# A change to a kernel

A Trainium2 kernel in raw Bass. Each change is traced through the code before it is run; then its result is given, and at the end why.

## The inputs

From the reference program:

~~~python
D_MODEL = 1024
BATCH = 1
SEQ = 512
DEPTH = 2
HEAD_DIM = 64
N_NSA_HEADS = 4
N_SSD_HEADS = 8
N_FOX_HEADS = 4
D_NSA = N_NSA_HEADS * HEAD_DIM
D_SSD = N_SSD_HEADS * HEAD_DIM
D_FOX = N_FOX_HEADS * HEAD_DIM
D_MIX = D_NSA + D_SSD + D_FOX
NSA_N_KV_TENSORS = 6
NSA_CMP_BLOCK = 32
NSA_CMP_STRIDE = 16
NSA_SLC_BLOCK = 64
NSA_TOP_N = 16
NSA_WINDOW = 512
NSA_Q_BLOCK = 64
SSD_GROUPS = 2
SSD_D_STATE = 64
SSD_CONV = 4
SSD_CHUNK = 128
SSD_CONV_DIM = D_SSD + 2 * SSD_GROUPS * SSD_D_STATE
FOX_Q_BLOCK = 128
D_FF = 2816
N_EXPERTS = 8
TOP_K = 2
MOE_BLOCK = 128
N_DENSE = (DEPTH + 1) // 2
N_MOE = DEPTH // 2
RMS_EPS = 1e-6
IN_SIZES = (D_NSA, NSA_N_KV_TENSORS * HEAD_DIM, 3 * N_NSA_HEADS,
            D_SSD, SSD_CONV_DIM, N_SSD_HEADS,
            D_FOX, D_FOX, D_FOX, N_FOX_HEADS)
D_IN = sum(IN_SIZES)
kernel_name = 'hybrid_nsa_ssd_fox_moe_block'
~~~

The reference program's inputs, by name, type and shape:

~~~text
x: float32 [1, 512, 1024]
attn_norm: float32 [2, 1024]
w_in: float32 [2, 1024, 2712]
nsa_q_norm: float32 [2, 64]
nsa_k_norm: float32 [2, 64]
nsa_cmp_pe_k: float32 [2, 32, 64]
nsa_cmp_pe_v: float32 [2, 32, 64]
nsa_cmp_w_k: float32 [2, 2048, 64]
nsa_cmp_w_v: float32 [2, 2048, 64]
ssd_conv_w: float32 [2, 4, 768]
ssd_conv_b: float32 [2, 768]
ssd_dt_bias: float32 [2, 8]
ssd_a_log: float32 [2, 8]
ssd_d: float32 [2, 8]
ssd_norm: float32 [2, 512]
fox_q_norm: float32 [2, 64]
fox_k_norm: float32 [2, 64]
fox_f_bias: float32 [2, 4]
w_out: float32 [2, 1024, 1024]
ffn_norm: float32 [2, 1024]
ffn_w1: float32 [1, 1024, 2816]
ffn_w3: float32 [1, 1024, 2816]
ffn_w2: float32 [1, 2816, 1024]
moe_router: float32 [1, 1024, 8]
moe_w1: float32 [1, 8, 1024, 2816]
moe_w3: float32 [1, 8, 1024, 2816]
moe_w2: float32 [1, 8, 2816, 1024]
~~~

## The kernel

This version passes the check below. Parts that the changes do not touch are left out, as marked.

~~~python
import concourse.bass as bass
from concourse import mybir
from concourse.alu_op_type import AluOpType as ALU
F32 = mybir.dt.float32
F32R = mybir.dt.float32r
BF16 = mybir.dt.bfloat16
I32 = mybir.dt.int32
ACT = mybir.ActivationFunctionType
AX = mybir.AxisListType
P = 128
DEPTH = 2
SEQ = 512
DM = 1024
NT = SEQ // P
KT = DM // P
HD = 64
NQ = 4
NF = 4
NS = 8
# ... lines 20 to 22 left out
CMP_BLK, CMP_STRIDE = 32, 16
NC = (SEQ - CMP_BLK) // CMP_STRIDE + 1
# ... lines 25 to 28 left out
C_Q, C_KV, C_G, C_Z, C_XBC, C_DT = 0, 256, 640, 652, 1164, 1932
N_XBC = 768
N_TOK = D_IN - N_XBC
# ... lines 32 to 36 left out
W_IN = [(C_XBC, 384, True, 0), (C_XBC + 384, 384, True, 3),
        (C_DT, 390, False, O_DT), (C_DT + 390, 390, False, O_DT + 390),
        (0, 388, False, 0), (388, 388, False, 388), (776, 388, False, 776)]
NW_IN = len(W_IN)
WO_N = 256
NW_OUT = DM // WO_N
WBUF = 392
XM = N_XBC // P
# ... lines 45 to 54 left out
START = 1
# ... lines 56 to 61 stand in the diff
                  moe_w2, out, depth=DEPTH, do_ffn=True):
    top = [nc.sbuf_base + (-nc.sbuf_base) % 32]
    def place(name, shape, dtype=F32, at=None):
        size = mybir.dt.size(dtype)
        for n in shape[1:]:
            size *= n
        size += -size % 32
        start = top[0] if at is None else at
        if at is None:
            top[0] += size
        else:
            region_end[0] = max(region_end[0], start + size)
        return nc.alloc_sbuf_tensor_at("b_" + name, shape, dtype, offset=start), start + size
    region_end = [0]
    def fixed(name, shape, dtype=F32):
        return place(name, shape, dtype)[0]
    ident = fixed("ident", [P, P])
# ... lines 79 to 81 left out
    ident_b = fixed("ident_b", [P, P], BF16)
    causal_b = fixed("causal_b", [P, P], BF16)
    causal_tb = fixed("causal_tb", [P, P], BF16)
    cmp_b = fixed("cmp_b", [P, NT, 32], BF16)
# ... lines 86 to 92 left out
    base_p = fixed("base_p", [P, NE, 2])
# ... lines 94 to 100 stand in the diff
    g_row = fixed("g_row", [P, DM])
    ssd_g = fixed("ssd_g", [P, 512])
# ... lines 103 to 109 stand in the diff
    rs_f = fixed("rs_f", [P, NT, 8])
# ... lines 111 to 119 left out
    acs = fixed("acs", [P, NT, NS])
    to_end = fixed("to_end", [P, NT, NS])
    e_acs = fixed("e_acs", [P, NT, NS])
# ... lines 123 to 130 stand in the diff
    coef = fixed("coef", [P, NQ, 3])
    ss_y = fixed("ss_y", [P, NT])
    rs_y = fixed("rs_y", [P, NT])
# ... lines 134 to 155 left out
    XH, o = place("XH", [P, NT, DM], at=base)
    proj, o2 = place("proj", [P, NT, N_TOK], at=o)
    h_tok, _ = place("h_tok", [P, NT, DM], at=o)
    x_new, _ = place("x_new", [P, NT, DM], at=o)
    hT_hi, o3 = place("hT_hi", [P, KT, SEQ], F32R, at=o2)
    hT_lo, o4 = place("hT_lo", [P, KT, SEQ], F32R, at=o3)
    w_raw, o5 = place("w_raw", [P, 2, KT, WBUF], at=o4)
    w_hi, o6 = place("w_hi", [P, 2, KT, WBUF], F32R, at=o5)
# ... lines 164 to 182 stand in the diff
    decay, b4 = place("decay", [P, NS, P], at=b3)
    xdt, b5 = place("xdt", [P, 512], at=b4)
    xdtd, b6 = place("xdtd", [P, 512], at=b5)
# ... lines 186 to 197 stand in the diff
    p_cmp, c9 = place("p_cmp", [P, NQ, 32], at=c8)
    pT_cmp, c10 = place("pT_cmp", [NC, NQ, P], at=c9)
# ... lines 200 to 222 left out
    bank = [nc.alloc_psum_tensor(f"bank{n}", [P, 512], F32) for n in range(8)]
    h_rows = nc.dram_tensor("h_rows", (SEQ, DM), F32).ap()
    slot_rows = nc.dram_tensor("slot_rows", (SLOTS + NB * P, 2), I32).ap()
    mix_sems = []
    def sem(name):
        mix_sems.append(nc.alloc_semaphore(name))
        return mix_sems[-1]
# ... lines 230 to 232 left out
    (grow_loaded, params_loaded, wcmp_loaded, router_loaded, stored) = map(
        sem, ("grow_loaded", "params_loaded", "wcmp_loaded", "router_loaded", "stored"))
    (cols_t, cols_ready, x_squared, ms_ready, rs_ready, h_ready, xt_done, xt_hi, xt_lo, w_hi_done, w_lo_done,
     unit_done, proj_out, conv_done, silu_done) = map(sem, (
         "cols_t", "cols_ready", "x_squared", "ms_ready", "rs_ready", "h_ready", "xt_done", "xt_hi", "xt_lo",
         "w_hi_done", "w_lo_done", "unit_done", "proj_out", "conv_done", "silu_done"))
    (soft_in, soft_exp, soft_ln, soft_done, head_sq, head_ms, head_rs, fox_ready, nsa_ready, sums_done, acs_ready,
     decays_ready, z_ready, tr_done, tr_out) = map(sem, (
         "soft_in", "soft_exp", "soft_ln", "soft_done", "head_sq", "head_ms", "head_rs", "fox_ready", "nsa_ready",
         "sums_done", "acs_ready", "decays_ready", "z_ready", "tr_done", "tr_out"))
    (u_ready, xdt_ready, ssd_scores, ssd_diff, ssd_exp, ssd_m, ssd_y, ssd_new, state_ready, y_gated, y_squared, y_ms,
     y_rs) = map(sem, (
         "u_ready", "xdt_ready", "ssd_scores", "ssd_diff", "ssd_exp", "ssd_m", "ssd_y", "ssd_new", "state_ready",
         "y_gated", "y_squared", "y_ms", "y_rs"))
    (scores_done, max_ready, exp_done, pT_done, pT_out_act, pT_out_dve, o_done, o_read) = map(sem, (
        "scores_done", "max_ready", "exp_done", "pT_done", "pT_out_act", "pT_out_dve", "o_done", "o_read"))
    (pe_added, kc_done, kc_ms, kc_rs, kc_ready, kcT_done, kcT_out, c_scores, c_shift, c_exp, c_prob, cT_done, cT_out,
     c_out, gate_exp, mixed) = map(sem, (
         "pe_added", "kc_done", "kc_ms", "kc_rs", "kc_ready", "kcT_done", "kcT_out", "c_scores", "c_shift", "c_exp",
         "c_prob", "cT_done", "cT_out", "c_out", "gate_exp", "mixed"))
    (res_added, logits_done, routed, ranks_done, dest_ready, gate_diff, gate_e2, dve_step, pe_step,
# ... lines 254 to 259 stand in the diff
    silu_out = [sem(f"silu_out{b}") for b in range(NB)]
    gu_ready = [sem(f"gu_ready{b}") for b in range(NB)]
    gT_done, gT_hi_done, gT_lo_done = sem("gT_done"), sem("gT_hi_done"), sem("gT_lo_done")
# ... lines 263 to 265 left out
    def keep(name):
        return nc.alloc_semaphore(name)
    clearing, pool_past = keep("clearing"), keep("pool_past")
    setup_done, setup_dve, layer_done, layer_go = keep("setup_done"), keep("setup_dve"), keep("layer_done"), keep("layer_go")
    scattered, slots_loaded, x_gathered, y_added = (keep("scattered"), keep("slots_loaded"), keep("x_gathered"),
                                                    keep("y_added"))
    units = []
    for j, (_, w, channels, off) in enumerate(W_IN):
# ... lines 274 to 277 left out
    att += [(NT + i, i, h, 4 + br, C_KV + HD * (3 + 2 * br), 256 * br + HD * h)
            for i in range(NT) for h in range(NQ) for br in range(2)]
# ... lines 280 to 285 stand in the diff
    def x_rows(t, src):
        return src[t * P:(t + 1) * P, :]
    def bc(ap, *shape):
        return ap.to_broadcast([P, *shape])
    w_in_v = w_in.rearrange("l (k p) n -> p (l k) n", p=P)
    w_out_v = w_out.rearrange("l (k p) n -> p (l k) n", p=P)
# ... lines 292 to 305 left out
    def _(sp):
# ... lines 307 to 328 left out
        with sp.Fori(0, depth) as layer:
            load_x(layer, XH, x_loaded)
            sp.dma_start(g_row[:], attn_norm[bass.ds(layer, 1), :].partition_broadcast(P)).then_inc(grow_loaded, 16)
            for j, (col, w, _, _) in enumerate(W_IN):
# ... lines 333 to 336 left out
                if j == 0:
                    small = [
# ... lines 339 to 349 left out
                        (prow[:, 24:28], fox_f_bias[bass.ds(layer, 1), :].partition_broadcast(P)),
# ... lines 351 to 356 stand in the diff
                    sp.dma_start(slot_v, empty_slot[:]).then_inc(router_loaded, 16)
            sp.wait_ge(unit_done, len(units))
            sp.dma_start(wcT[0:HD], w_ck_v[:, bass.ds(layer * CMP_BLK, CMP_BLK), :]).then_inc(wcmp_loaded, 16)
            sp.dma_start(wcT[HD:P], w_cv_v[:, bass.ds(layer * CMP_BLK, CMP_BLK), :]).then_inc(wcmp_loaded, 16)
            sp.wait_ge(h_ready, NT)
# ... lines 362 to 371 stand in the diff
# ... lines 372 to 404 left out
    def _(pool):
        def step(ins, count=[0]):
# ... lines 407 to 420 left out
        for dst, fill in ((cmp_b, NEG), (cmp_01, 0.0)):
# ... lines 422 to 445 left out
        for half in range(HALVES):
# ... lines 447 to 453 stand in the diff
            def link(ins):
                n_step[0] += 1
                ins.then_inc(pool_step, 1)
                pool.wait_ge(pool_step, n_step[0])
            def power(dst, src, n, wait, count, done, rows=P):
                pool.wait_ge(wait, count)
                nc.gpsimd.tensor_tensor(dst, src, minus_half[0:rows, 0:n], ALU.pow).then_inc(done, 1)
# ... lines 461 to 466 left out
            pool.wait_ge(proj_out, unit_of[5][-1] + 1)
            nc.gpsimd.tensor_tensor(sq_n[:, :, 0:256], proj[:, :, 0:256], proj[:, :, 0:256], ALU.mult)
            kvw = proj[:, :, C_KV + 128:C_KV + 384].rearrange("p t (a b) -> p t a b", a=2)[:, :, :, 0:HD]
# ... lines 470 to 475 stand in the diff
# ... lines 476 to 484 left out
                if c:
                    pool.wait_ge(ssd_y, c)
                    pool.wait_ge(y_gated, c)
                link(nc.gpsimd.tensor_tensor(v(xdt), xs_c, bc(dt_t[:, c, :].unsqueeze(2), NS, HD), ALU.mult))
# ... lines 489 to 496 stand in the diff
# ... lines 497 to 541 left out
    def _(pe):
        mm, tr = nc.tensor.matmul, nc.tensor.transpose
# ... lines 544 to 548 left out
        with pe.Fori(0, depth) as layer:
            n_xt, n_step = [0], [0]
            def finish(ins):
                n_step[0] += 1
                ins.then_inc(pe_step, 1)
                pe.wait_ge(pe_step, n_step[0])
            def transpose_tokens(src, read=xt_lo):
                for k in range(KT):
# ... lines 557 to 562 left out
# ... lines 563 to 569 stand in the diff
                s = j % 2
                if u == unit_of[j][0]:
                    pe.wait_ge(w_lo_done, j + 1)
# ... lines 573 to 586 left out
            mm(bank[6][:, 32:64], ones[:], dta[:].rearrange("p t h -> p (t h)"), start=True, stop=True)
# ... lines 588 to 615 stand in the diff
# ... lines 616 to 635 left out
                if c < NT - 1:
                    for g in range(2):
                        gp = slice(g * HD, (g + 1) * HD)
# ... lines 639 to 644 stand in the diff
                for h in range(NS):
# ... lines 646 to 679 stand in the diff
                pe.wait_ge(pT_out_act if by_act[u] else pT_out_dve, nth_out[u])
                if u == first_of[g] and g >= 2:
                    pe.wait_ge(o_read, g - 1)
                for j in range(i + 1):
                    last = mm(bank[6 + g % 2][:, place_:place_ + HD], probT[:, u % 2, tile[j]],
                              proj[:, j, vcol:vcol + HD], start=j == 0, stop=j == i)
# ... lines 686 to 725 stand in the diff
# ... lines 726 to 851 left out
    def _(act):
        fn = nc.scalar.activation
        act.wait_ge(setup_done, 1)
        with act.Fori(0, depth) as layer:
            n_xt = [0]
            def heads(dst):
                for k in range(KT):
                    n = n_xt[0]
                    act.wait_ge(xt_done, n + 1)
                    fn(dst[:, k, :], bank[n % 2][:], ACT.Copy).then_inc(xt_hi, 1)
                    n_xt[0] += 1
            def split_hi(j):
# ... lines 864 to 866 left out
                if NW_IN <= j < NW_IN + 2:
                    act.wait_ge(mixed, 9)
                elif j >= NW_IN + 2:
# ... lines 870 to 876 stand in the diff
                    act.wait_ge(unit_done, u + 1)
# ... lines 878 to 891 left out
            for m in range(XM):
                act.wait_ge(conv_done, m + 1)
                fn(xcT[:, m, :], xcT[:, m, :], ACT.Silu).then_inc(silu_done, 1)
            move_units(2)
# ... lines 896 to 902 stand in the diff
            act.wait_ge(soft_exp, 2)
            fn(e12[:], e12[:], ACT.Ln, bias=1.0).then_inc(soft_ln, 1)
            move_units(4)
# ... lines 906 to 943 stand in the diff
                if c:
# ... lines 945 to 966 stand in the diff
                        act.wait_ge(o_done, v - 1)
# ... lines 968 to 984 stand in the diff
                act.wait_ge(res_added, (NW_OUT - 1) * NT + t + 1)
                fn(XH[:, t, :], x_new[:, t, :], ACT.Square, accum_out=ss_x[:, t:t + 1]).then_inc(x_squared, 1)
# ... lines 987 to 1075 left out
    def _(dve):
        tt, ts, stt = nc.vector.tensor_tensor, nc.vector.tensor_scalar, nc.vector.scalar_tensor_tensor
        copy, total = nc.vector.tensor_copy, nc.vector.tensor_reduce
        dve.wait_ge(setup_done, 1)
        with dve.Fori(0, depth) as layer:
            n_step, n_xt = [0], [0]
            def link(ins):
                n_step[0] += 1
                ins.then_inc(dve_step, 1)
                dve.wait_ge(dve_step, n_step[0])
            def mean(ss, n, done):
                ts(ss, ss, 1.0 / n, EPS, ALU.mult, ALU.add).then_inc(done, 1)
            def remainders():
                for k in range(KT):
                    n = n_xt[0]
                    dve.wait_ge(xt_hi, n + 1)
                    tt(hT_lo[:, k, :], bank[n % 2][:], hT_hi[:, k, :].bitcast(F32), ALU.subtract).then_inc(xt_lo, 1)
                    n_xt[0] += 1
            def split_lo(j):
# ... lines 1095 to 1101 stand in the diff
                for tap in range(3, -1, -1):
# ... lines 1103 to 1120 left out
            remainders()
# ... lines 1122 to 1129 stand in the diff
                conv(m)
            split_lo(3)
# ... lines 1132 to 1138 stand in the diff
            stt(g12[:, :, 0:8], dt_t[:], -1.0, dt_t[:], ALU.mult, ALU.min)
            stt(g12[:, :, 8:12], logf[:], -1.0, logf[:], ALU.mult, ALU.min).then_inc(soft_in, 1)
# ... lines 1141 to 1151 left out
            tt(logf_before[:, 3, :], logf_before[:, 2, :], logf[:, 2, :], ALU.add).then_inc(soft_done, 1)
# ... lines 1153 to 1173 stand in the diff
                   bc(rs_n[:, t, 0:4].unsqueeze(2), 4, HD), ALU.mult)
            for n in range(2):
# ... lines 1176 to 1183 stand in the diff
                    dve.wait_ge(ssd_y, c)
# ... lines 1185 to 1217 left out
                else:
# ... lines 1219 to 1246 stand in the diff
                b = bank[6 + g % 2]
# ... lines 1248 to 1264 left out
                    last = tt(XH[:, i, 0:256], o_acc[:], o_part[:], ALU.add)
# ... lines 1266 to 1279 stand in the diff
                        dve.wait_ge(o_done, v - 1)
# ... lines 1281 to 1304 stand in the diff
                    dve.wait_ge(unit_done, len(units) + v + 1)
# ... lines 1306 to 1460 left out
def kernel(**inputs):
# ... lines 1462 to 1467 left out
    for name in _INS:
# ... lines 1469 to 1472 left out
        args.append(nc.dram_tensor(f"in_{name}_dram", a.shape, _mybir.dt.from_np(a.dtype), kind="ExternalInput").ap())
    args.append(nc.dram_tensor("out_0_dram", (SEQ, DM), _mybir.dt.float32, kind="ExternalOutput").ap())
# ... lines 1475 to 1477 left out
~~~

## The check

Each version is built for the chip and then run in the instruction-level simulator with its race detector on. The run must end, and the outputs must be finite and agree with the reference within bounds. A version can fail by a data race, a semaphore race, a deadlock, NaN or inf, wrong values, a read of memory that it has not written, or a refusal by the build. The simulator fills memory that was never written with NaN and refuses most reads of bytes that still belong to an earlier tile.

## Change 1, to the kernel above

~~~diff
--- before.py
+++ after.py
@@ -56,6 +56,8 @@
 SLOTS = NE * SEQ
 R_CW, R_CB, R_QN, R_KN, R_QF, R_KF, R_PE = 0, 24, 30, 31, 32, 33, 34
 NR = R_PE + CMP_BLK
+N_PARAMS = 14
+NCR = 2 * NF + 2
 def build_program(nc, x, attn_norm, w_in, nsa_q_norm, nsa_k_norm, pe_k, pe_v, w_ck, w_cv,
                   conv_w, conv_b, dt_bias, a_log, ssd_d, ssd_norm, fox_q_norm, fox_k_norm,
                   fox_f_bias, w_out, ffn_norm, ffn_w1, ffn_w3, ffn_w2, router, moe_w1, moe_w3,
@@ -94,7 +96,7 @@
     seg = fixed("seg", [P, 3, NSEG])
     seg_i = fixed("seg_i", [P, 2, NSEG], I32)
     seg_before = fixed("seg_before", [P, NSEG, NSEG])
-    minus_half = fixed("minus_half", [P, 64])
+    minus_half = fixed("minus_half", [P, 32])
     is_moe = fixed("is_moe", [P, 1])
     is_dense = fixed("is_dense", [P, 1])
     empty_slot = fixed("empty_slot", [P, SLOTS // P + NB, 2], I32)
@@ -103,7 +105,7 @@
     prow = fixed("prow", [P, 28])
     stack = fixed("stack", [NR, P])
     cols = fixed("cols", [P, NR])
-    qcol = fixed("qcol", [66, 2])
+    qcol = fixed("qcol", [P, 2])
     ss_x = fixed("ss_x", [P, NT])
     rs_x = fixed("rs_x", [P, NT])
     ss_f = fixed("ss_f", [P, NT, 8])
@@ -123,8 +125,9 @@
     e_end = fixed("e_end", [P, NT, NS])
     e_tot = fixed("e_tot", [P, NT, NS])
     gate_e = fixed("gate_e", [P, NT, 12])
-    neg_max = fixed("neg_max", [P, 2, 8])
-    sums = fixed("sums", [P, 2, 8])
+    neg_max = fixed("neg_max", [P, 8])
+    c_t = fixed("c_t", [P, NT, NF])
+    c_hi = fixed("c_hi", [P, NT, NF], F32R)
     sum_f = fixed("sum_f", [P, NT, NF])
     sum_n = fixed("sum_n", [P, NT, NQ, 3])
     neg_max_c = fixed("neg_max_c", [P, NQ])
@@ -164,19 +167,23 @@
     w_lo, o7 = place("w_lo", [P, 2, KT, WBUF], F32R, at=o6)
     xbcT, o8 = place("xbcT", [P, XM, SEQ + 4], at=o7)
     xcT, o9 = place("xcT", [P, XM, SEQ], at=o8)
-    qa, o10 = place("qa", [P, NT, NF, 66], at=o9)
-    ka, o11 = place("ka", [P, NT, NF, 66], at=o10)
+    qa, o10 = place("qa", [P, NT, NF, HD], at=o9)
+    ka, o11 = place("ka", [P, NT, NF, HD], at=o10)
     qn, o12 = place("qn", [P, NT, 6, HD], at=o11)
     assert o12 <= nc.sbuf_usable_end, (o12, nc.sbuf_usable_end)
     sq_f = XH[:, :, 0:512]
     sq_n = XH[:, :, 512:896]
-    qT_f, a1 = place("qT_f", [66, NF, SEQ], at=o5)
-    kT_f, a2 = place("kT_f", [66, NF, SEQ], at=a1)
-    qT_n, a3 = place("qT_n", [HD, 6, SEQ], at=a2)
-    wcT, a4 = place("wcT", [P, CMP_BLK, HD], at=a3)
-    prob, a5 = place("prob", [P, 2, SEQ], at=a4)
-    probT, a6 = place("probT", [P, 2, SEQ], at=a5)
-    assert a6 <= o7, (a6, o7)
+    q_f, a1 = place("q_f", [P, NF, SEQ], F32R, at=o5)
+    kh_f, a2 = place("kh_f", [P, NF, SEQ], F32R, at=a1)
+    kl_f, a3 = place("kl_f", [P, NF, SEQ], F32R, at=a2)
+    q_n, a4 = place("q_n", [P, NQ, SEQ], F32R, at=a3)
+    kh_n, a5 = place("kh_n", [P, 2, SEQ], F32R, at=a4)
+    kl_n, a6 = place("kl_n", [P, 2, SEQ], F32R, at=a5)
+    wcT, a7 = place("wcT", [P, CMP_BLK, HD], at=a6)
+    assert a7 <= o7, (a7, o7)
+    wo_raw, d1 = place("wo_raw", [P, 2, KT, WO_N], at=o4)
+    c_k, d2 = place("c_k", [P, NF, SEQ], F32R, at=d1)
+    assert d2 <= o5, (d2, o5)
     xs_tok, b1 = place("xs_tok", [P, NT, 512], at=o2)
     b_tok, b2 = place("b_tok", [P, NT, P], at=b1)
     u_dta, b3 = place("u_dta", [P, NS, P], at=b2)
@@ -186,12 +193,17 @@
     xs_d, b7 = place("xs_d", [P, 512], at=b6)
     state, b8 = place("state", [P, 256], at=b7)
     kvT, b9 = place("kvT", [P, SEQ], at=b8)
-    assert b9 <= o4, (b9, o4)
+    y_sq, b10 = place("y_sq", [P, 512], at=b9)
+    c_q, b11 = place("c_q", [P, SEQ], F32R, at=b10)
+    c_src, b12 = place("c_src", [P, NT, 1 + NF, NCR], at=b11)
+    assert b12 <= o4, (b12, o4)
+    prob, e1 = place("prob", [P, 3, SEQ], at=o2)
+    probT, e2 = place("probT", [P, 2, SEQ], at=e1)
     kv_pe, c1 = place("kv_pe", [P, 2, CMP_BLK, CMP_STRIDE], at=o7)
     kc_n, c2 = place("kc_n", [NC, HD], at=c1)
     kc_sq, c3 = place("kc_sq", [NC, HD], at=c2)
     vc, c4 = place("vc", [NC, HD], at=c3)
-    kcT, c5 = place("kcT", [HD, NC], at=c4)
+    kcT, c5 = place("kcT", [P, 2, NC + 1], F32R, at=c4)
     ss_c, c6 = place("ss_c", [NC, 1], at=c5)
     rs_c, c7 = place("rs_c", [NC, 1], at=c6)
     y_t, c8 = place("y_t", [P, 512], at=c7)
@@ -254,6 +266,7 @@
      pool_step) = map(sem, (
          "res_added", "logits_done", "routed", "ranks_done", "dest_ready", "gate_diff", "gate_e2", "dve_step",
          "pe_step", "pool_step"))
+    tr_lo, c_ready, c_set, kcT_lo = sem("tr_lo"), sem("c_ready"), sem("c_set"), sem("kcT_lo")
     f_loaded = [sem(f"f_loaded{s}") for s in range(2)]
     f_hi, f_lo, f_used2 = sem("f_hi"), sem("f_lo"), sem("f_used2")
     h13_done = [sem(f"h13_done{b}") for b in range(NB)]
@@ -280,6 +293,7 @@
     NU = len(att)
     by_act = [i in (1, 2) for _, i, *_ in att]
     nth_out = [sum(by_act[:u + 1]) if by_act[u] else u + 1 - sum(by_act[:u + 1]) for u in range(NU)]
+    s_bank = (0, 1, 5)
     last_of = [max(u for u in range(NU) if att[u][0] == g) for g in range(2 * NT)]
     first_of = [min(u for u in range(NU) if att[u][0] == g) for g in range(2 * NT)]
     z_col = slice(C_Z, C_Z + 512)
@@ -351,6 +365,7 @@
                         (ssd_g[:], ssd_norm[bass.ds(layer, 1), :].partition_broadcast(P)),
                         (router_sb[:], router.rearrange("l (k p) n -> p (l k) n", p=P)),
                     ]
+                    assert len(small) == N_PARAMS
                     sp.wait_ge(setup_done, 1)
                     for dst, src in small:
                         sp.dma_start(dst, src).then_inc(params_loaded, 16)
@@ -362,10 +377,10 @@
             sp.dma_start(g_row[:], ffn_norm[bass.ds(layer, 1), :].partition_broadcast(P)).then_inc(grow_loaded, 16)
             for n in range(NW_OUT):
                 j = NW_IN + n
-                sp.wait_ge(w_lo_done, j - 1)
-                sp.dma_start(w_raw[:, j % 2, :, 0:WO_N], w_out_v[:, bass.ds(layer * KT, KT), n * WO_N:(n + 1) * WO_N]
+                sp.wait_ge(w_lo_done, max(j - 1, NW_IN))
+                sp.dma_start(wo_raw[:, j % 2], w_out_v[:, bass.ds(layer * KT, KT), n * WO_N:(n + 1) * WO_N]
                              ).then_inc(wraw_loaded[j % 2], 16)
-                if n == 0:
+                if n == 1:
                     sp.wait_ge(mixed, 9)
                     load_x(layer, x_new, x_again)
             sp.wait_ge(res_added, NW_OUT * NT)
@@ -447,7 +462,7 @@
             nc.gpsimd.memset(base_p[:, :, half], float(half * NB * P))
         step(nc.gpsimd.tensor_scalar(e0[:], iota_e[:], 0.0, None, ALU.is_equal))
         nc.gpsimd.nop().then_inc(setup_done, 1)
-        pool.dma_start(h_rows[0:P, 0:64], minus_half[:]).then_inc(y_added, 16)
+        pool.dma_start(h_rows[0:P, 0:32], minus_half[:]).then_inc(y_added, 16)
         pool.wait_ge(y_added, 16)
         with pool.Fori(0, depth) as layer:
             n_step = [0]
@@ -470,6 +485,16 @@
             nc.gpsimd.tensor_tensor(sq_n[:, :, 256:384].rearrange("p t (a b) -> p t a b", a=2), kvw, kvw,
                                     ALU.mult).then_inc(head_sq, 1)
             power(rs_n[:].rearrange("p t h -> p (t h)"), ss_n[:].rearrange("p t h -> p (t h)"), 24, head_ms, 2, head_rs)
+            pool.wait_ge(unit_done, len(units))
+            nc.gpsimd.memset(c_src[:, :, 0, 2 * NF:NCR], 1.0)
+            link(nc.gpsimd.memset(c_src[:, :, 1:1 + NF, 0:2 * NF], 0.0))
+            for h in range(NF):
+                for at in (h, NF + h):
+                    nc.gpsimd.memset(c_src[:, :, 1 + h, at:at + 1], 1.0)
+            nc.gpsimd.memset(c_q[:].bitcast(F32), 0.0)
+            pool.wait_ge(w_lo_done, NW_IN)
+            nc.gpsimd.memset(c_k[:].bitcast(F32), 0.0)
+            nc.gpsimd.memset(kcT[:, :, NC:NC + 1].bitcast(F32), 0.0).then_inc(c_set, 1)
             for c in range(NT):
                 xs_c = xs_tok[:, c, :].rearrange("p (h d) -> p h d", h=NS)
                 def v(t):
@@ -489,8 +514,8 @@
                 nc.gpsimd.tensor_tensor(v(xdtd), v(xdt), bc(e_end[:, c, :].unsqueeze(2), NS, HD), ALU.mult)
                 nc.gpsimd.tensor_tensor(v(xs_d), xs_c, bc(prow[:, 16:24].unsqueeze(2), NS, HD), ALU.mult
                                         ).then_inc(xdt_ready, 1)
+            power(rs_c[:], ss_c[:], 1, kc_ms, 1, kc_rs, NC)
             power(rs_y[:], ss_y[:], NT, y_ms, 1, y_rs)
-            power(rs_c[:], ss_c[:], 1, kc_ms, 1, kc_rs, NC)
             power(rs_x[:], ss_x[:], NT, ms_ready, 2, rs_ready)
             pool.wait_ge(router_loaded, 16)
             pool.wait_ge(dest_ready, 1)
@@ -563,7 +588,7 @@
                     n_xt[0] += 1
             pe.wait_ge(h_ready, NT)
             transpose_tokens(h_tok)
-            pe.wait_ge(params_loaded, 14 * 16)
+            pe.wait_ge(params_loaded, N_PARAMS * 16)
             tr(bank[7][:, 0:NR], stack[:], ident[0:NR, 0:NR]).then_inc(cols_t, 1)
             pe.wait_ge(xt_lo, KT)
             for u, (j, m, channels, off, w) in enumerate(units):
@@ -588,28 +613,38 @@
             mm(bank[6][:, 64:80], upper[:], logf[:].rearrange("p t h -> p (t h)"), start=True, stop=False)
             mm(bank[6][:, 64:80], ones[:], logf_before[:].rearrange("p t h -> p (t h)"), start=False, stop=True
                ).then_inc(sums_done, 1)
-            pe.wait_ge(silu_done, XM)
-            n_tr = [0]
-            def one_transpose(parts):
+            n_tr, n_lo = [0], [0]
+            read_by = []
+            def one_transpose(parts, with_lo=False):
                 n = n_tr[0]
-                if n >= 2:
-                    pe.wait_ge(tr_out, n - 1)
-                for dst, src, rows in parts(bank[n % 2]):
+                if n >= 4:
+                    pe.wait_ge(*read_by[n - 4])
+                elif n == 2:
+                    pe.wait_ge(proj_out, len(units))
+                for dst, src, rows in parts(bank[n % 4]):
                     last = tr(dst, src, ident[0:rows, 0:rows])
                 last.then_inc(tr_done, 1)
                 n_tr[0] += 1
+                n_lo[0] += with_lo
+                read_by.append((tr_lo, n_lo[0]) if with_lo else (tr_out, n_tr[0]))
             tile = [slice(t * P, (t + 1) * P) for t in range(NT)]
+            pe.wait_ge(silu_done, XM)
             for c in range(NT):
                 one_transpose(lambda b: [(b[:, tile[m]], xcT[:, m, tile[c]], P) for m in range(4)])
             one_transpose(lambda b: [(b[:, tile[c]], xcT[:, 4, tile[c]], P) for c in range(NT)])
             pe.wait_ge(fox_ready, 1)
             for h in range(NF):
                 for src in (qa, ka):
-                    one_transpose(lambda b: [(b[0:66, tile[t]], src[:, t, h, :], P) for t in range(NT)])
+                    one_transpose(lambda b: [(b[0:HD, tile[t]], src[:, t, h, :], P) for t in range(NT)], True)
             pe.wait_ge(nsa_ready, 1)
             for h in range(6):
-                one_transpose(lambda b: [(b[0:HD, tile[t]], qn[:, t, h, :], P) for t in range(NT)])
+                one_transpose(lambda b: [(b[0:HD, tile[t]], qn[:, t, h, :], P) for t in range(NT)], True)
             one_transpose(lambda b: [(b[:, tile[t]], proj[:, t, C_KV:C_KV + P], P) for t in range(NT)])
+            pe.wait_ge(c_ready, 1)
+            for n in range(1 + NF):
+                one_transpose(lambda b: [(b[0:NCR, tile[t]], c_src[:, t, n, :], P) for t in range(NT)])
+            for sem_, count in read_by[-4:]:
+                pe.wait_ge(sem_, count)
             for c in range(NT):
                 pe.wait_ge(u_ready, c + 1)
                 if c:
@@ -639,6 +674,18 @@
                         last = mm(bank[7][gp, 0:256], b_tok[:, c, gp], xdtd[:, g * 256:(g + 1) * 256],
                                   start=True, stop=True)
                     last.then_inc(ssd_new, 1)
+                if c == 0:
+                    pe.wait_ge(pe_added, 2)
+                    pe.wait_ge(wcmp_loaded, 32)
+                    pe.wait_ge(tr_out, len(read_by))
+                for j in range(c * CMP_BLK // NT, (c + 1) * CMP_BLK // NT):
+                    for kv in range(2):
+                        rows = slice(kv * HD, (kv + 1) * HD)
+                        late = j // CMP_STRIDE
+                        last = mm(bank[kv][0:NC, 0:HD], kv_pe[rows, late, late:late + NC, j % CMP_STRIDE],
+                                  wcT[rows, j, :], start=j == 0, stop=j == CMP_BLK - 1)
+                if c == NT - 1:
+                    last.then_inc(kc_done, 1)
                 pe.wait_ge(ssd_m, c + 1)
                 if c:
                     pe.wait_ge(y_gated, c)
@@ -646,34 +693,25 @@
                     last = mm(bank[6][:, h * HD:(h + 1) * HD], decay[:, h, :], xdt[:, h * HD:(h + 1) * HD],
                               start=True, stop=True)
                 last.then_inc(ssd_y, 1)
+            pe.wait_ge(tr_out, len(read_by))
+            pe.wait_ge(tr_lo, 14)
+            pe.wait_ge(kc_ms, 1)
             pe.wait_ge(y_gated, NT)
-            pe.wait_ge(pe_added, 2)
-            pe.wait_ge(wcmp_loaded, 32)
-            for kv in range(2):
-                rows = slice(kv * HD, (kv + 1) * HD)
-                for j in range(CMP_BLK):
-                    late = j // CMP_STRIDE
-                    last = mm(bank[4][0:NC, kv * HD:(kv + 1) * HD],
-                              kv_pe[rows, late, late:late + NC, j % CMP_STRIDE], wcT[rows, j, :],
-                              start=j == 0, stop=j == CMP_BLK - 1)
-                if kv == 0:
-                    finish(last)
-            last.then_inc(kc_done, 1)
-            pe.wait_ge(kc_ready, 1)
-            tr(bank[5][0:HD, 0:NC], kc_n[:], ident[0:NC, 0:NC]).then_inc(kcT_done, 1)
-            pe.wait_ge(tr_out, 20)
             def scores(u):
                 g, i, h, keys, _, _ = att[u]
                 n = (i + 1) * P
-                b = bank[u % 2]
-                q_, k_ = (qT_f[:, h, tile[i]], kT_f[:, h, 0:n]) if keys is None else (
-                    qT_n[:, h, tile[i]], qT_n[:, keys, 0:n])
-                mm(b[:, 0:n], q_, k_, start=True, stop=False)
+                b = bank[s_bank[u % 3]]
+                q_, kh, kl = (q_f[:, h], kh_f[:, h], kl_f[:, h]) if keys is None else (
+                    q_n[:, h], kh_n[:, keys - 4], kl_n[:, keys - 4])
+                mm(b[:, 0:n], q_[:, tile[i]], kh[:, 0:n], start=True, stop=False)
+                mm(b[:, 0:n], q_[:, tile[i]], kl[:, 0:n], start=False, stop=False)
+                if keys is None:
+                    mm(b[:, 0:n], c_q[:, tile[i]], c_k[:, h, 0:n], start=False, stop=False)
                 mm(b[:, n - P:n], ident_b[:], causal_b[:], start=False, stop=True).then_inc(scores_done, 1)
             def turn(u):
                 pe.wait_ge(exp_done, u + 1)
                 for j in range(att[u][1] + 1):
-                    last = tr(bank[2 + u % 2][:, tile[j]], prob[:, u % 2, tile[j]], ident[:])
+                    last = tr(bank[2 + u % 2][:, tile[j]], prob[:, u % 3, tile[j]], ident[:])
                 last.then_inc(pT_done, 1)
             def weigh(u):
                 g, i, h, _, vcol, place_ = att[u]
@@ -686,40 +724,42 @@
                 last.then_inc(o_done, 1)
             def cmp_scores(i):
                 if i == 0:
-                    pe.wait_ge(kcT_out, 1)
+                    pe.wait_ge(kcT_lo, 1)
                 else:
-                    pe.wait_ge(c_shift, i)
+                    pe.wait_ge(o_read, NT + i)
                 for h in range(NQ):
-                    o_ = bank[5][:, 32 * h:32 * h + NC]
-                    mm(o_, qT_n[:, h, tile[i]], kcT[:], start=True, stop=False)
-                    last = mm(o_, ident_b[:], cmp_b[:, i, 0:NC], start=False, stop=True)
+                    o_ = bank[4][:, 256 + 32 * h:256 + 32 * (h + 1)]
+                    mm(o_, q_n[:, h, tile[i]], kcT[:, 0, :], start=True, stop=False)
+                    mm(o_, q_n[:, h, tile[i]], kcT[:, 1, :], start=False, stop=False)
+                    last = mm(o_, ident_b[:], cmp_b[:, i, :], start=False, stop=True)
                 last.then_inc(c_scores, 1)
             def cmp_turn(i):
                 pe.wait_ge(c_prob, i + 1)
                 for h in range(NQ):
-                    last = tr(bank[5][0:NC, tile[h]], p_cmp[:, h, 0:NC], ident[:])
+                    last = tr(bank[4][0:NC, tile[h]], p_cmp[:, h, 0:NC], ident[:])
                 last.then_inc(cT_done, 1)
             def cmp_weigh(i):
                 pe.wait_ge(cT_out, i + 1)
-                if i:
-                    pe.wait_ge(o_read, NT + i)
                 for h in range(NQ):
                     last = mm(bank[4][:, h * HD:(h + 1) * HD], pT_cmp[:, h, :], vc[:], start=True, stop=True)
                 last.then_inc(c_out, 1)
-            for u in range(NU + 2):
+            for u in range(NU + 4):
                 if u < NU:
                     scores(u)
-                if 1 <= u <= NU:
-                    turn(u - 1)
-                if u >= 2:
-                    weigh(u - 2)
+                if 2 <= u < NU + 2:
+                    turn(u - 2)
+                if u == 6:
+                    pe.wait_ge(kc_ready, 1)
+                    tr(bank[4][0:HD, 0:NC], kc_n[:], ident[0:NC, 0:NC]).then_inc(kcT_done, 1)
+                if 3 <= u < NU + 3:
+                    weigh(u - 3)
                 for i in range(NT):
                     at = u - first_of[NT + i]
-                    if at == 0:
+                    if at == 4:
                         cmp_scores(i)
-                    if at == 4:
+                    if at == 8:
                         cmp_turn(i)
-                    if at == 6:
+                    if at == 10:
                         cmp_weigh(i)
             pe.wait_ge(mixed, 9)
             transpose_tokens(XH)
@@ -870,7 +910,8 @@
                     act.wait_ge(unit_done, len(units) + (j - NW_IN - 1) * NT)
                 elif j >= 2:
                     act.wait_ge(unit_done, unit_of[j - 2][-1] + 1)
-                fn(w_hi[:, s, :, 0:w], w_raw[:, s, :, 0:w], ACT.Copy).then_inc(w_hi_done, 1)
+                src = w_raw[:, s, :, 0:w] if j < NW_IN else wo_raw[:, s]
+                fn(w_hi[:, s, :, 0:w], src, ACT.Copy).then_inc(w_hi_done, 1)
             def move_units(j):
                 for u in unit_of[j]:
                     _, m, channels, off, w = units[u]
@@ -896,7 +937,7 @@
             split_hi(4)
             move_units(3)
             split_hi(5)
-            act.wait_ge(params_loaded, 14 * 16)
+            act.wait_ge(params_loaded, N_PARAMS * 16)
             act.wait_ge(soft_in, 1)
             fn(neg_a[:], prow[:, 8:16], ACT.Exp).then_inc(soft_exp, 1)
             fn(e12[:], g12[:], ACT.Exp).then_inc(soft_exp, 1)
@@ -906,38 +947,48 @@
             split_hi(6)
             move_units(5)
             move_units(6)
-            act.wait_ge(proj_out, len(units))
-            fn(proj[:, :, z_col], proj[:, :, z_col], ACT.Silu).then_inc(z_ready, 1)
-            act.wait_ge(acs_ready, 1)
-            fn(e_acs[:], acs[:], ACT.Exp)
-            fn(e_end[:], to_end[:], ACT.Exp)
-            act.wait_ge(fox_ready, 1)
-            fn(e_tot[:].rearrange("p t h -> p (t h)"), bank[6][:, 32:64], ACT.Exp).then_inc(decays_ready, 1)
-            fn(gate_e[:], proj[:, :, C_G:C_G + 12], ACT.Exp, scale=-1.0).then_inc(gate_exp, 1)
             n_tr = [0]
-            def take(dst, rows, gain=None):
+            def take(dst, rows):
                 n = n_tr[0]
                 act.wait_ge(tr_done, n + 1)
-                if gain is None:
-                    fn(dst, bank[n % 2][0:rows, :], ACT.Copy).then_inc(tr_out, 1)
-                else:
-                    fn(dst, bank[n % 2][0:rows, :], ACT.Copy, scale=gain).then_inc(tr_out, 1)
+                fn(dst, bank[n % 4][0:rows, :], ACT.Copy).then_inc(tr_out, 1)
+                n_tr[0] += 1
+            def take_head(dst, gain, both):
+                n = n_tr[0]
+                act.wait_ge(tr_done, n + 1)
+                if both:
+                    fn(dst[HD:P], bank[n % 4][0:HD, :], ACT.Copy, scale=gain[0:HD])
+                fn(dst[0:HD], bank[n % 4][0:HD, :], ACT.Copy, scale=gain[0:HD]).then_inc(tr_out, 1)
                 n_tr[0] += 1
             for c in range(NT):
                 take(xs_tok[:, c, :], P)
             take(b_tok[:].rearrange("p t n -> p (t n)"), P)
+            act.wait_ge(acs_ready, 1)
+            fn(c_hi[:], c_t[:], ACT.Copy)
+            fn(e_acs[:], acs[:], ACT.Exp)
+            fn(e_end[:], to_end[:], ACT.Exp)
+            fn(e_tot[:].rearrange("p t h -> p (t h)"), bank[6][:, 32:64], ACT.Exp).then_inc(decays_ready, 1)
             act.wait_ge(cols_ready, 1)
             for h in range(NF):
-                take(qT_f[:, h, :], 66, qcol[:, 1:2])
-                take(kT_f[:, h, :], 66, cols[0:66, R_KF:R_KF + 1])
+                take_head(q_f[:, h, :], qcol[:, 1:2], False)
+                take_head(kh_f[:, h, :], cols[:, R_KF:R_KF + 1], True)
             for h in range(6):
-                take(qT_n[:, h, :], HD, qcol[0:HD, 0:1] if h < NQ else cols[0:HD, R_KN:R_KN + 1])
+                if h < NQ:
+                    take_head(q_n[:, h, :], qcol[:, 0:1], False)
+                else:
+                    take_head(kh_n[:, h - NQ, :], cols[:, R_KN:R_KN + 1], True)
             take(kvT[:], P)
+            act.wait_ge(c_set, 1)
+            take(c_q[0:NCR], NCR)
+            for h in range(NF):
+                take(c_k[0:NCR, h, :], NCR)
+            act.wait_ge(proj_out, len(units))
+            fn(proj[:, :, z_col], proj[:, :, z_col], ACT.Silu).then_inc(z_ready, 1)
             def square_y(c):
                 act.wait_ge(y_gated, c + 1)
                 if c:
                     act.wait_ge(y_squared, c)
-                fn(probT[:, 0, :], XH[:, c, 256:768], ACT.Square, accum_out=ss_y[:, c:c + 1]).then_inc(y_squared, 1)
+                fn(y_sq[:], XH[:, c, 256:768], ACT.Square, accum_out=ss_y[:, c:c + 1]).then_inc(y_squared, 1)
             for c in range(NT):
                 act.wait_ge(ssd_diff, c + 1)
                 fn(decay[:], decay[:], ACT.Exp).then_inc(ssd_exp, 1)
@@ -945,22 +996,26 @@
                     square_y(c - 1)
             square_y(NT - 1)
             act.wait_ge(y_squared, NT)
-            act.wait_ge(kcT_done, 1)
-            fn(kcT[:], bank[5][0:HD, 0:NC], ACT.Copy, scale=cols[0:HD, R_KN:R_KN + 1]).then_inc(kcT_out, 1)
+            fn(gate_e[:], proj[:, :, C_G:C_G + 12], ACT.Exp, scale=-1.0).then_inc(gate_exp, 1)
             def exps(u):
                 g, i, h, keys, _, _ = att[u]
                 n = (i + 1) * P
                 act.wait_ge(max_ready, u + 1)
-                if u >= 2:
-                    act.wait_ge(pT_done, u - 1)
+                if u >= 3:
+                    act.wait_ge(pT_done, u - 2)
                 total = sum_f[:, i, h:h + 1] if keys is None else sum_n[:, i, h, keys - 3:keys - 2]
-                fn(prob[:, u % 2, 0:n], bank[u % 2][:, 0:n], ACT.Exp, bias=neg_max[:, 0, u % 8:u % 8 + 1],
+                fn(prob[:, u % 3, 0:n], bank[s_bank[u % 3]][:, 0:n], ACT.Exp, bias=neg_max[:, u % 8:u % 8 + 1],
                    accum_out=total).then_inc(exp_done, 1)
-            for u in range(NU + 1):
+            for u in range(NU + 4):
                 if u < NU:
                     exps(u)
-                if u and by_act[u - 1]:
-                    v = u - 1
+                if u == 8:
+                    act.wait_ge(kcT_done, 1)
+                    for rows in (slice(HD, P), slice(0, HD)):
+                        last = fn(kcT[rows, 0, 0:NC], bank[4][0:HD, 0:NC], ACT.Copy, scale=cols[0:HD, R_KN:R_KN + 1])
+                    last.then_inc(kcT_out, 1)
+                v = u - 2
+                if 0 <= v < NU and by_act[v]:
                     n = (att[v][1] + 1) * P
                     act.wait_ge(pT_done, v + 1)
                     if v >= 2:
@@ -968,17 +1023,17 @@
                     fn(probT[:, v % 2, 0:n], bank[2 + v % 2][:, 0:n], ACT.Copy).then_inc(pT_out_act, 1)
                 for i in range(NT):
                     at = u - first_of[NT + i]
-                    if at == 2:
+                    if at == 6:
                         act.wait_ge(c_shift, i + 1)
                         fn(p_cmp[:, :, 0:NC], p_cmp[:, :, 0:NC], ACT.Exp).then_inc(c_exp, 1)
-                    if at == 5:
+                    if at == 9:
                         act.wait_ge(cT_done, i + 1)
                         if i:
                             act.wait_ge(c_out, i)
-                        fn(pT_cmp[:].rearrange("c h q -> c (h q)"), bank[5][0:NC, :], ACT.Copy).then_inc(cT_out, 1)
+                        fn(pT_cmp[:].rearrange("c h q -> c (h q)"), bank[4][0:NC, :], ACT.Copy).then_inc(cT_out, 1)
             split_hi(NW_IN)
+            heads(hT_hi)
             split_hi(NW_IN + 1)
-            heads(hT_hi)
             split_hi(NW_IN + 2)
             split_hi(NW_IN + 3)
             for t in range(NT):
@@ -1095,7 +1150,8 @@
                 s = j % 2
                 w = W_IN[j][1] if j < NW_IN else WO_N
                 dve.wait_ge(w_hi_done, j + 1)
-                tt(w_lo[:, s, :, 0:w], w_raw[:, s, :, 0:w], w_hi[:, s, :, 0:w].bitcast(F32), ALU.subtract
+                src = w_raw[:, s, :, 0:w] if j < NW_IN else wo_raw[:, s]
+                tt(w_lo[:, s, :, 0:w], src, w_hi[:, s, :, 0:w].bitcast(F32), ALU.subtract
                    ).then_inc(w_lo_done, 1)
             def conv(m):
                 dve.wait_ge(proj_out, m + 1)
@@ -1122,8 +1178,7 @@
             dve.wait_ge(cols_t, 1)
             link(copy(cols[:], bank[7][:, 0:NR]))
             for n, row in enumerate((R_QN, R_QF)):
-                ts(qcol[0:HD, n:n + 1], cols[0:HD, row:row + 1], HD ** -0.5, None, ALU.mult)
-                last = copy(qcol[HD:66, n:n + 1], cols[HD:66, row:row + 1])
+                last = ts(qcol[:, n:n + 1], cols[:, row:row + 1], HD ** -0.5, None, ALU.mult)
             last.then_inc(cols_ready, 1)
             split_lo(2)
             for m in range(3):
@@ -1132,7 +1187,7 @@
             for m in range(3, XM):
                 conv(m)
             split_lo(4)
-            dve.wait_ge(params_loaded, 14 * 16)
+            dve.wait_ge(params_loaded, N_PARAMS * 16)
             dve.wait_ge(proj_out, unit_of[3][-1] + 1)
             tt(dt_t[:], proj[:, :, O_DT:O_DT + NS], bc(prow[:, 0:8].unsqueeze(1), NT, NS), ALU.add)
             link(tt(logf[:], proj[:, :, O_FF:O_FF + NF], bc(prow[:, 24:28].unsqueeze(1), NT, NF), ALU.add))
@@ -1153,21 +1208,19 @@
             dve.wait_ge(head_rs, 1)
             for n, (dst, off) in enumerate(((qa, O_QF), (ka, O_KF))):
                 for t in range(NT):
-                    tt(dst[:, t, :, 0:HD], proj[:, t, off:off + 256].rearrange("p (h d) -> p h d", d=HD),
-                       bc(rs_f[:, t, 4 * n:4 * n + 4].unsqueeze(2), NF, HD), ALU.mult)
-            nc.vector.memset(qa[:, :, :, 65:66], 1.0)
-            nc.vector.memset(ka[:, :, :, 64:65], 1.0)
+                    last = tt(dst[:, t], proj[:, t, off:off + 256].rearrange("p (h d) -> p h d", d=HD),
+                              bc(rs_f[:, t, 4 * n:4 * n + 4].unsqueeze(2), NF, HD), ALU.mult)
+            last.then_inc(fox_ready, 1)
             split_lo(6)
             dve.wait_ge(head_sq, 2)
             link(total(ss_n[:], sq_n.rearrange("p t (h d) -> p t h d", d=HD), AX.X, ALU.add))
             mean(ss_n[:], HD, head_ms)
             dve.wait_ge(sums_done, 1)
-            link(copy(acs[:].rearrange("p t h -> p (t h)"), bank[6][:, 0:32]))
-            tt(to_end[:].rearrange("p t h -> p (t h)"), bank[6][:, 32:64], acs[:].rearrange("p t h -> p (t h)"),
-               ALU.subtract).then_inc(acs_ready, 1)
-            c_log = bank[6][:, 64:80].rearrange("p (t h) -> p t h", h=NF)
-            copy(qa[:, :, :, 64], c_log)
-            ts(ka[:, :, :, 65], c_log, -1.0, None, ALU.mult).then_inc(fox_ready, 1)
+            flat_th = "p t h -> p (t h)"
+            link(copy(acs[:].rearrange(flat_th), bank[6][:, 0:32]))
+            copy(c_t[:].rearrange(flat_th), bank[6][:, 64:80])
+            tt(to_end[:].rearrange(flat_th), bank[6][:, 32:64], acs[:].rearrange(flat_th), ALU.subtract
+               ).then_inc(acs_ready, 1)
             dve.wait_ge(head_rs, 2)
             for t in range(NT):
                 tt(qn[:, t, 0:4, :], proj[:, t, 0:256].rearrange("p (h d) -> p h d", d=HD),
@@ -1176,8 +1229,39 @@
                 kv_ = C_KV + P * (n + 1)
                 last = tt(qn[:, :, 4 + n, :], proj[:, :, kv_:kv_ + HD], bc(rs_n[:, :, 4 + n].unsqueeze(2), NT, HD), ALU.mult)
             last.then_inc(nsa_ready, 1)
+            dve.wait_ge(decays_ready, 1)
+            dve.wait_ge(c_set, 1)
+            c_h = c_hi[:].bitcast(F32)
+            copy(c_src[:, :, 0, 0:NF], c_h)
+            tt(c_src[:, :, 0, NF:2 * NF], c_t[:], c_h, ALU.subtract)
+            ts(c_src[:, :, 1:1 + NF, 2 * NF], c_h, -1.0, None, ALU.mult)
+            tt(c_src[:, :, 1:1 + NF, 2 * NF + 1], c_h, c_t[:], ALU.subtract).then_inc(c_ready, 1)
+            n_take = [NT + 1]
+            def take_lo(dst, src, gain, both):
+                dve.wait_ge(tr_out, n_take[0] + 1)
+                b = bank[n_take[0] % 4]
+                if both:
+                    link(stt(dst[0:HD], b[0:HD, :], gain[0:HD], src[0:HD].bitcast(F32), ALU.mult, ALU.subtract))
+                    copy(dst[HD:P], dst[0:HD].bitcast(F32)).then_inc(tr_lo, 1)
+                else:
+                    stt(dst[HD:P], b[0:HD, :], gain[0:HD], src[0:HD].bitcast(F32), ALU.mult, ALU.subtract
+                        ).then_inc(tr_lo, 1)
+                n_take[0] += 1
+            for h in range(NF):
+                take_lo(q_f[:, h, :], q_f[:, h, :], qcol[:, 1:2], False)
+                take_lo(kl_f[:, h, :], kh_f[:, h, :], cols[:, R_KF:R_KF + 1], True)
+            for h in range(6):
+                if h < NQ:
+                    take_lo(q_n[:, h, :], q_n[:, h, :], qcol[:, 0:1], False)
+                else:
+                    take_lo(kl_n[:, h - NQ, :], kh_n[:, h - NQ, :], cols[:, R_KN:R_KN + 1], True)
             def by_head(ap):
                 return ap.rearrange("p (h d) -> p h d", h=NS)
+            dve.wait_ge(tr_out, 20)
+            for v in range(2):
+                at = R_PE + CMP_STRIDE * v
+                tt(kv_pe[:, v], kvT[:].rearrange("p (b j) -> p b j", j=CMP_STRIDE),
+                   bc(cols[:, at:at + CMP_STRIDE].unsqueeze(1), CMP_BLK, CMP_STRIDE), ALU.add).then_inc(pe_added, 1)
             for c in range(NT):
                 dve.wait_ge(ssd_scores, c + 1)
                 if c:
@@ -1219,28 +1303,14 @@
                     link(tt(y_t[:], bank[6][:], xs_d[:], ALU.add))
                 dve.wait_ge(z_ready, 1)
                 tt(XH[:, c, 256:768], y_t[:], proj[:, c, z_col], ALU.mult).then_inc(y_gated, 1)
-            dve.wait_ge(tr_out, 20)
-            for v in range(2):
-                at = R_PE + CMP_STRIDE * v
-                tt(kv_pe[:, v], kvT[:].rearrange("p (b j) -> p b j", j=CMP_STRIDE),
-                   bc(cols[:, at:at + CMP_STRIDE].unsqueeze(1), CMP_BLK, CMP_STRIDE), ALU.add).then_inc(pe_added, 1)
-            dve.wait_ge(y_squared, NT)
-            mean(ss_y[:], 512, y_ms)
             dve.wait_ge(kc_done, 1)
-            copy(vc[:], bank[4][0:NC, HD:P])
-            link(copy(kc_n[:], bank[4][0:NC, 0:HD]))
+            copy(vc[:], bank[1][0:NC, 0:HD])
+            link(copy(kc_n[:], bank[0][0:NC, 0:HD]))
             link(tt(kc_sq[:], kc_n[:], kc_n[:], ALU.mult))
             link(total(ss_c[:], kc_sq[:], AX.X, ALU.add))
             mean(ss_c[:], HD, kc_ms)
-            dve.wait_ge(y_rs, 1)
-            for c in range(NT):
-                last = stt(XH[:, c, 256:768], XH[:, c, 256:768], rs_y[:, c:c + 1], ssd_g[:], ALU.mult, ALU.mult)
-            last.then_inc(mixed, 1)
-            dve.wait_ge(kc_rs, 1)
-            ts(kc_n[:], kc_n[:], rs_c[:], None, ALU.mult).then_inc(kc_ready, 1)
-            dve.wait_ge(gate_exp, 1)
-            link(ts(gate_e[:], gate_e[:], 1.0, None, ALU.add))
-            link(nc.vector.reciprocal(gate_e[:], gate_e[:]))
+            dve.wait_ge(y_squared, NT)
+            mean(ss_y[:], 512, y_ms)
             def finalize(g):
                 i = g % NT
                 dve.wait_ge(o_done, last_of[g] + 1)
@@ -1266,14 +1336,31 @@
                 last.then_inc(o_read, 1)
                 dve.wait_ge(o_read, g + 1)
                 dve.sem_inc(mixed, 1)
-            for u in range(NU + 3):
+            for u in range(NU + 5):
                 if u < NU:
                     n = (att[u][1] + 1) * P
                     dve.wait_ge(scores_done, u + 1)
-                    total(neg_max[:, 0, u % 8:u % 8 + 1], bank[u % 2][:, 0:n], AX.X, ALU.max, negate=True
+                    total(neg_max[:, u % 8:u % 8 + 1], bank[s_bank[u % 3]][:, 0:n], AX.X, ALU.max, negate=True
                           ).then_inc(max_ready, 1)
-                if 1 <= u <= NU and not by_act[u - 1]:
-                    v = u - 1
+                if u == 4:
+                    dve.wait_ge(kc_rs, 1)
+                    ts(kc_n[:], kc_n[:], rs_c[:], None, ALU.mult).then_inc(kc_ready, 1)
+                if u == 5:
+                    dve.wait_ge(gate_exp, 1)
+                    link(ts(gate_e[:], gate_e[:], 1.0, None, ALU.add))
+                    link(nc.vector.reciprocal(gate_e[:], gate_e[:]))
+                if u == 6:
+                    dve.wait_ge(y_rs, 1)
+                    for c in range(NT):
+                        last = stt(XH[:, c, 256:768], XH[:, c, 256:768], rs_y[:, c:c + 1], ssd_g[:], ALU.mult, ALU.mult)
+                    last.then_inc(mixed, 1)
+                if u == 9:
+                    dve.wait_ge(kcT_out, 1)
+                    link(stt(kcT[0:HD, 1, 0:NC], bank[4][0:HD, 0:NC], cols[0:HD, R_KN:R_KN + 1],
+                             kcT[0:HD, 0, 0:NC].bitcast(F32), ALU.mult, ALU.subtract))
+                    copy(kcT[HD:P, 1, 0:NC], kcT[0:HD, 1, 0:NC].bitcast(F32)).then_inc(kcT_lo, 1)
+                v = u - 2
+                if 0 <= v < NU and not by_act[v]:
                     n = (att[v][1] + 1) * P
                     dve.wait_ge(pT_done, v + 1)
                     if v >= 2:
@@ -1281,24 +1368,24 @@
                     copy(probT[:, v % 2, 0:n], bank[2 + v % 2][:, 0:n]).then_inc(pT_out_dve, 1)
                 for i in range(NT):
                     at = u - first_of[NT + i]
-                    s_c = bank[5][:, 0:P].rearrange("p (h c) -> p h c", h=NQ)[:, :, 0:NC]
+                    s_c = bank[4][:, 256:384].rearrange("p (h c) -> p h c", h=NQ)[:, :, 0:NC]
                     pc = p_cmp[:, :, 0:NC]
-                    if at == 1:
+                    if at == 5:
                         dve.wait_ge(c_scores, i + 1)
                         if i:
                             dve.wait_ge(cT_done, i)
                         link(total(neg_max_c[:], s_c, AX.X, ALU.max, negate=True))
                         tt(pc, s_c, bc(neg_max_c[:].unsqueeze(2), NQ, NC), ALU.add).then_inc(c_shift, 1)
-                    if at == 3:
+                    if at == 7:
                         dve.wait_ge(c_exp, i + 1)
                         link(tt(pc, pc, bc(cmp_01[:, i, 0:NC].unsqueeze(1), NQ, NC), ALU.mult))
                         total(sum_n[:, i, :, 0], pc, AX.X, ALU.add).then_inc(c_prob, 1)
                 for g in range(2 * NT):
-                    if u == last_of[g] + 3:
+                    if u == last_of[g] + 4:
                         finalize(g)
             split_lo(NW_IN)
+            remainders()
             split_lo(NW_IN + 1)
-            remainders()
             for n in range(NW_OUT):
                 for t in range(NT):
                     v = n * NT + t
~~~

### Trace

1. Hunks, in order.
 - Constants: `N_PARAMS = 14`, `NCR = 10`. `minus_half` narrows to 32; `qcol` becomes 128 rows; `neg_max` loses an axis; `sums` goes; `c_t`, `c_hi` appear.
 - Layout: `qa`/`ka` 64 wide; fp32r `q_f`, `kh_f`, `kl_f`, `q_n`, `kh_n`, `kl_n` at `o5`; `wo_raw`, `c_k` at `o4`; `y_sq`, `c_q`, `c_src` after `kvT`; `prob` (3 slots) and `probT` at `o2`; `kcT` doubled.
 - Semaphores `tr_lo`, `c_ready`, `c_set`, `kcT_lo`; score banks (0, 1, 5).
 - SP: output weights go to `wo_raw`. Pool: memsets and `c_set`, two powers swapped.
 - PE: transposes over banks 0–3, compression matmuls inside the SSD loop on banks 0/1, a deeper attention pipeline, compressed branch on bank 4.
 - ACT and DVE: matching moves, hi/lo splits, `kv_pe` earlier, later schedule offsets.

2. Space. From `o2` to `o4` there are 32768 bytes. `xs_tok` 8192, `b_tok` 2048, `u_dta` 4096, `decay` 4096, three of 2048, `state` 1024, `kvT` 2048, `y_sq` 2048, `c_q` 2048, `c_src` 800: 32544, so the assert holds. At `o4`, 16384 + 8192 = 24576 against 25088. At `o5`, four of 8192, two of 4096 and `wcT` 8192 give 49152 against 50176. All fit.

3. `prob` + `probT` take 6144 + 4096 bytes, exactly `xs_tok` + `b_tok`. Can ACT write `prob` while these are read? `exps(0)` needs `max_ready`, thus `scores_done`, and PE issues scores after `pe.wait_ge(y_gated, NT)`. The last `y_gated` follows the Pool products through `xdt_ready` and PE's own `b_tok` reads, so it closes. `y_sq` at 27 KiB is clear of both.

4. `c_k` lies in old `w_raw` slot 1. Pool waits `w_lo_done, NW_IN` before its memset, after every split. SP waits `max(j - 1, NW_IN)`: 7, 7, 8, 9 for j = 7..10. j = 9 reuses slot 1 after split 7, when `w_lo_done` is 8. `wo_raw` ends where `c_k` starts.

5. Transposes: n = 0–3 `xs_tok`, 4 `b_tok`, 5–12 FoX, 13–18 NSA, 19 `kvT`, 20 `c_q`, 21–24 `c_k`. Is a bank rewritten while DVE still reads its remainder? n = 9 waits `read_by[5]`, (`tr_lo`, 1); DVE increments it after `tr_out` 6, so both readers are through. n = 20 waits (`tr_lo`, 12) from n = 16. n = 2 waits `proj_out, len(units)`. DVE starts at `n_take` 5, bank 1, the bank PE used. ACT and DVE never read one bank together, as each remainder waits for the increment on ACT's last copy.

6. Could this chain deadlock? DVE reaches `take_lo` after `decays_ready` and `c_set`. ACT gives `decays_ready` after five takes and `acs_ready`, which DVE has already issued. Pool gives `c_set` after `head_ms` 2 and `w_lo_done` 7, both earlier on DVE, and after all units, earlier on PE. PE at n = 9 waits only for `tr_lo` 1. No cycle. Totals: `tr_out` 25, `tr_lo` 8 + 6 = 14, as waited.

7. Bank 6: ACT formerly waited `fox_ready` before `e_tot`. Now `acs_ready` is on DVE's last bank 6 read, after `copy(c_t[...])`. `c_hi` follows that wait, and `decays_ready` follows `c_hi` on ACT, whose queue the Trainium skill (PSUM) gives as strict FIFO.

8. Arithmetic of the bias. `c_src` row 0 holds hi(4), lo(4), 1, 1; row 1+h holds ones at h and 4+h, then -hi, -lo. The product is c(query) − c(key). Pool zeros before setting ones, with a `link` between. Rows 10–127 of `c_q` and `c_k` are zeroed before ACT's rows arrive, ordered by `c_set`. `q_f` stacks hi over lo, `kh_f` and `kl_f` repeat in both halves: four products, the whole dot product. `stt` has one PSUM input and SBUF operands all at partition 0; writing at 64 is aligned to a quadrant.

9. Compression matmuls: j = 0–7 at c = 0, 24–31 at c = 3; kv 0 in bank 0, kv 1 in bank 1. The two use different row halves; the Trainium skill (PSUM) forbids different row tiles in one bank at once, and here the banks differ. Each bank has one group, so no `first_mm` clears another. The SSD score lines are left out; the printed SSD matmuls use 6 and 7. `pe_added` is issued on DVE before its SSD loop, so c = 0 does not hang. DVE copies banks 0 and 1 before `kc_ms`, which PE awaits before `scores(0)`.

10. `kv_pe` and `kcT` overlay `xbcT`. Pool's `kcT` memset follows `w_lo_done` 7, from `split_lo(6)`, after all convolutions in DVE's FIFO. `kv_pe` is DVE's own later write, behind DVE's own `link` waits that follow the convolutions.

11. Attention, taking NU = 48 (the fox half of `att` is left out). `scores(u)` reuses bank of u−3: iteration u−1 ran `turn(u-3)` after `exp_done` u−2, closing it. `exps(u)` waits `pT_done` u−2, freeing `prob` slot u−3. `turn(u-2)` reuses the bank of u−4, whose copy `weigh(u-4)` awaited. The `probT` copy waits `o_done` v−1.

12. Bank 4. kc transpose at PE 6, ACT reads at 8, DVE at 9, `cmp_scores(0)` at 20 after `kcT_lo`. Then DVE 21, ACT 22, DVE 23, PE 24, ACT 25, PE 26; `finalize(4)` at DVE 27. `cmp_scores(1)` at PE 28 waits `o_read` 5, that finalize; DVE at 27 needs only `scores(27)` and weighs already issued. Last: i = 3 starts at 44 after `finalize(6)` at 43, weighs at 50 (range to 51), `finalize(7)` at 51 (range to 52). No trip is cut off.

13. Is column 31 readable? Pool zeros `kcT[:, :, NC]`. `cmp_b[:, i, :]` now includes column 31, whose fill is in left-out lines; the result column is never read by DVE, which slices `0:NC`. The printed loop fills `cmp_b` as a whole name; nothing printed shows a hole.

14. Tail. `split_hi(7)` overwrites `q_f` and its neighbours after `mixed` 9: one from the y scaling at u = 6, eight from finalizes. `heads` before `split_hi(8)` matches `remainders` before `split_lo(8)` on DVE; behind `mixed` 9, the PE transposes that these follow need only `xt_lo`. `minus_half` 32 covers the largest printed power widths.

15. Weighing: every moved reuse has an ordering line. The riskiest new access is the shared bank 0–3 rotation with two readers, closed by `pe.wait_ge(*read_by[n - 4])`. What remains unsettled is the left-out fill of column 31, the SSD banks, and the fp32r memsets through `bitcast(F32)`. The forecast is a pass.

Verdict before the run: it passes the check (chance of passing: 80 in 100).

### Result

The version passed the check.

## Why change 1 passed

A near version failed with a data race:

~~~text
PsumBankConflict: PSUM bank conflict (core 0): DVE READ(bank5) and the earlier PE WRITE(bank5) both use PSUM bank 5, partitions 0-31, and nothing orders them: the earlier instruction is PE instruction #905 and engine DVE is only synchronized with PE instructions through #893.
Prior Instruction I-2308 :  PE Matmult out=[dt.float32@bank5_set:[[512, 128], [1, 128]]] in=[dt.bfloat16@b_causal_b_54_set:[[128, 128], [1, 128]], dt.bfloat16@b_ident_b_53_set:[[128, 128], [1, 128]]] start_tensor_calc=False stop_tensor_calc=True tile_size=(128, 128) tile_position=(0, 0)  update:S[scores_done]++1
[cut]
~~~

From that version to this one:

~~~diff
--- before.py
+++ after.py
@@ -696,4 +696,6 @@
             pe.wait_ge(tr_out, len(read_by))
             pe.wait_ge(tr_lo, 14)
+            pe.wait_ge(kc_ms, 1)
+            pe.wait_ge(y_gated, NT)
             def scores(u):
                 g, i, h, keys, _, _ = att[u]
~~~

The tight place is the hand-over of banks from SSD to attention. `s_bank = (0, 1, 5)` puts every third score tile in bank 5, and compression results sit in banks 0 and 1.

PE therefore needs the engine that reads those banks to be finished. `pe.wait_ge(y_gated, NT)` does this for bank 5: DVE increments `y_gated` at the end of each chunk, after that chunk's reads. `pe.wait_ge(kc_ms, 1)` follows DVE's copies `copy(vc[:], bank[1][0:NC, 0:HD])` and `copy(kc_n[:], bank[0][0:NC, 0:HD])`.

The near version lacks exactly these two lines. Its message names a PE write of bank 5, the `ident_b`/`causal_b` matmul that increments `scores_done`, against a DVE read. Likely this is `scores(2)`: three units of four matmuls make 12, and 905 − 893 = 12 if waits are not numbered. The DVE read is likely in the left-out SSD lines for the last chunk.

The message gives the rule: two engines on one bank and the same partitions need an ordering. The Trainium skill (PSUM) also makes this a hardware error, by bank and quadrant. Each wait alone might suffice for bank 5, since `kc_ms` comes later on DVE (not run).

The trace in hindsight. The forecast was right. Step 14 is false in one detail: with `s = j % 2`, as `split_lo` prints it, `split_hi(7)` fills slot 1 of `w_hi`, which starts 12544 bytes past `o5`, so it overwrites `kh_f` and `kl_f` and not `q_f`; `split_hi(8)`, behind the same `mixed` wait, overwrites `q_f`. Steps 3 and 9 quoted the deciding waits, but used `y_gated` for the `prob` overlay and `kc_ms` for banks 0 and 1. Bank 5, where the near version broke, was never tied to them; step 15 left "the SSD banks" open and named the transpose rotation as riskiest.

Step 11 rested on left-out lines for NU = 48, step 13 on the unseen fill of column 31, step 9 on the unseen SSD banks. The pass settles column 31, the fp32r memsets and the SSD banks for this check, not for the chip.

To carry over. When a change gives a PSUM bank to a new user, find the earlier engine's last read of that bank and what orders the new writer behind it, such as a wait, made directly or through another engine, on the increment of that read or of a later compute instruction of that engine; check each bank, not just the SBUF overlay the same wait protects.
